# A change to a kernel

A Trainium2 kernel in raw Bass. Each change is traced through the code before it is run; then its result is given, and at the end why.

## The inputs

From the reference program:

~~~python
D_MODEL = 1024
BATCH = 1
SEQ = 256
DEPTH = 1
GRID_W = 64
CTX_LEN = 256
N_MIXERS = 2
MIXER_DELTA = 0
MIXER_HYENA = 1
N_DELTA_LAYERS = (DEPTH - MIXER_DELTA + N_MIXERS - 1) // N_MIXERS
N_HYENA_LAYERS = (DEPTH - MIXER_HYENA + N_MIXERS - 1) // N_MIXERS
EPS = 1e-6
DN_HEAD_DIM = 128
DN_HEADS = D_MODEL // DN_HEAD_DIM
DN_INNER = DN_HEADS * DN_HEAD_DIM
DN_CONV = 5
DN_CHUNK = 64
DN_CHUNK_LOG2 = 6
DN_PROJ = 4 * DN_INNER + 4 * DN_HEADS
HY_WIDTH = D_MODEL
HY_SHORT = 3
HY_BANDS = 16
HY_EMB = 1 + 2 * HY_BANDS
HY_FF = 64
HY_FAST = 0.3
HY_SLOW = 1.5
HY_TARGET = 1e-2
PEER_HEADS = 8
PEER_NKEYS = 128
PEER_EXPERTS = PEER_NKEYS * PEER_NKEYS
PEER_DK = 256
PEER_TOPK = 16
PEER_BLOCK = 128
DEPTH_2 = 2
D_MIX = D_MODEL
SSD_WIDTH = D_MIX // 2
SSD_HEAD_DIM = 64
SSD_HEADS = SSD_WIDTH // SSD_HEAD_DIM
SSD_GROUPS = 2
SSD_STATE = 64
SSD_CONV = 4
SSD_CONV_DIM = SSD_WIDTH + 2 * SSD_GROUPS * SSD_STATE
SSD_CHUNK = 128
DT_MIN = 0.001
DT_MAX = 0.1
HGRN_WIDTH = D_MIX // 4
def setup_inputs(seed=0):
    out = dict(first_inputs(seed))
    for name, value in second_inputs(seed + 1).items():
        if name != "x":
            out[name + "_2"] = value
    return out
def setup_inputs(seed=0):
    import zlib
    import numpy as np
    out = dict(_drawn_inputs(seed))
    spreads = {}
    factors = {'norm_g': 3.61,
     'dn_norm_g': 5.266,
     'norm_mix_g_2': 3.36,
     'norm_ffn_g_2': 3.298,
     'final_norm_g_2': 2.896,
     'conv_b_2': 6.155,
     'ssd_d_2': 2.807,
     'ssd_norm_g_2': 5.566,
     'hgrn_lower_bounds_2': 6.656,
     'hgrn_norm_g_2': 8.0,
     'b_grp_2': 6.705,
     'b_exp_2': 5.292}
    for name, (base, spread) in spreads.items():
        noise = np.random.default_rng([zlib.crc32(name.encode()), seed]).standard_normal(out[name].shape)
        drawn = base * np.exp(spread * noise) if base else spread * noise
        out[name] = jnp.asarray(drawn.astype(out[name].dtype))
    for name, factor in factors.items():
        out[name] = (out[name] * factor).astype(out[name].dtype)
    return out
~~~

## The kernel

This version passes the check below. Parts that the changes do not touch are left out, as marked.

~~~python
from contextlib import ExitStack
import numpy as np
import concourse.bass as bass
from concourse import mybir
F32 = mybir.dt.float32
U32 = mybir.dt.uint32
F32R = mybir.dt.float32r
ALU = mybir.AluOpType
ACT = mybir.ActivationFunctionType
AX = mybir.AxisListType.X
P = 128
T = 256
NT = T // P
D = 1024
KC = D // P
EPS = 1e-6
CW = 512
# ... lines 18 to 24 left out
PH, NK, TOPK = 8, 128, 16
LAYERS = 2
SSD_H, HG_H, RE_H, HD = 8, 4, 4, 64
TAPS2 = 4
GATE_FLOOR = 1e-30
NGRP, EPG, NEXP, FE = 4, 8, 32, 256
# ... lines 31 to 35 left out
    row, col = i[:, None], i[None, :]
# ... lines 37 to 49 left out
        half, size = 1 << lev, 2 << lev
# ... lines 51 to 61 left out
    half = HD // 2
# ... lines 63 to 67 left out
    lg = np.log1p(-np.exp2(-5.0 - np.arange(RE_H)))
# ... lines 69 to 77 left out
    out, at = [], {}
    n = 0
    for k, v in parts.items():
        at[k] = (n, v.shape[1])
# ... lines 82 to 85 left out
class Steps:
    def __init__(self, sem, names, base=0, done=None):
        self.sem, self.names, self.at = sem, names, {n: base + i + 1 for i, n in enumerate(names)}
        assert len(self.at) == len(names)
        self.n, self.base, self.done = 0, base, done if done is not None else [base]
    def mark(self, ins, name):
        assert self.names[self.n] == name, (self.n, self.names[self.n], name)
        assert self.done[0] == self.base + self.n
        self.done[0] += 1
        self.n += 1
        ins.then_inc(self.sem, 1)
    def wait(self, eng, name):
        eng.wait_ge(self.sem, self.at[name])
class Chain:
    def __init__(self, eng, sem):
        self.eng, self.sem, self.n = eng, sem, 0
# ... lines 102 to 105 left out
def bc(ap, axis, n):
    v = ap.unsqueeze(axis)
    shape = list(v.shape)
    shape[axis] = n
    return v.broadcast_to(shape)
def build(nc, io):
    ctx = ExitStack()
    with ctx:
        def sb(name, shape, dt=F32):
            return ctx.enter_context(nc.sbuf_tensor(name, shape, dt))
        def sem(name):
            return ctx.enter_context(nc.semaphore(name))
        WORDS = NRING * SLOT + 32768 + 3 * P + 2 * NT * D + D + 3 * T + 256 + 1536
        slab_at = (nc.sbuf_base + 31) // 32 * 32
        ring = sb("ring", [P, WORDS])
# ... lines 121 to 132 left out
        ident, ones, iota = cst[:, 0:P], cst[:, P:2 * P], cst[:, 2 * P:3 * P]
        X_at = taken[0]
        X = fixed(NT * D).rearrange("p (t d) -> p t d", t=NT)
        hT_at = taken[0]
        hT = fixed(KC * T).rearrange("p (k t) -> p k t", k=KC)
# ... lines 138 to 142 left out
        PS = ctx.enter_context(nc.psum_tensor("PS", [P, 8, 512], F32))
        def arena(off, *shape):
            n = int(np.prod(shape))
            v = ring[:, RB + off:RB + off + n]
            if len(shape) == 1:
                return v
            names = "abcd"[:len(shape)]
            return v.rearrange(f"p ({' '.join(names)}) -> p {' '.join(names)}",
                               **{names[i]: shape[i] for i in range(1, len(shape))})
        MOD = arena(26624, 6, D)
# ... lines 153 to 164 left out
        stream = []
# ... lines 166 to 196 left out
        GRP = 4
        CHUNK = GRP * CW
# ... lines 199 to 311 left out
                dv_s.mark(nc.vector.scalar_tensor_tensor(A, cols[:, :, 1, :], 1.0, bc(gcol, 1, 2), ALU.add, ALU.mult), "A")
# ... lines 313 to 351 left out
        def release_ring(after):
            k = [s[0] for s in stages].index(after) + 1
            stream.append(lambda sp: sp.wait_ge(s_bar, all_at(k - 1)))
        def out_norm_stage(tag, rows, rT, first, gain, tmp, pool, mods, sc, sh, dest, A, sq, HN, split=None, logits=None):
# ... lines 356 to 476 left out
                    dv_s.mark(V_.tensor_tensor(split[0][:, 1, 0], HN[:, 0], split[1][:, 0, 0], ALU.subtract), ("low", 0))
# ... lines 478 to 486 left out
        gate = arena(24576, NT, D)
# ... lines 488 to 658 left out
        V, K = ([(w, t, b) for b in range(2) for t in range(NQ)] for w in "vk")
# ... lines 660 to 774 left out
            c(D_.tensor_copy(Gc, tr_bank("G")[:, 0:64].rearrange("p (t c) -> p t c", t=NQ)))
            c(D_.tensor_copy(Gtot, tr_bank("G")[:, 64:128].rearrange("p (t c) -> p t c", t=NQ)))
# ... lines 777 to 816 left out
                    dn2_pe.mark(nc.tensor.matmul(PS[:, 1 + i % 2, :], pick, rn[:, i // 4 % 2, :], start=True, stop=True), ("bc", i))
# ... lines 818 to 852 left out
                    nc.tensor.matmul(tr_bank("G")[:, o:o + 8], MASK[m], g16[:, t, d * 8:d * 8 + 8], start=True, stop=True)
                ins = nc.tensor.matmul(tr_bank("G")[:, 64 + t * 16:80 + t * 16], ones, g16[:, t, :], start=True, stop=True)
# ... lines 855 to 870 left out
        HB = DN_BLOCK
# ... lines 872 to 1264 left out
                    dl_dv[d].mark(V.tensor_tensor(s, s, per_head(egl, d, gi), ALU.mult), (gi, "sg"))
# ... lines 1266 to 1269 left out
                    dl_dv[d].mark(V.tensor_tensor(s, s, wide(d, "ds"), ALU.add), (gi, "s"))
# ... lines 1271 to 1614 left out
        G = arena(0, NK, T)
        GQ = 4
        NHOT = 4
        hot = ring[:, 8192:12288].rearrange("p (b a q k) -> p b a q k", b=NHOT, a=2, q=GQ)
# ... lines 1619 to 1844 left out
        def tail_stage(tag, gain, off, final=None, mix=None, gb_mix=None, store=None, loaded=(), rows=None):
            tmp, sq2 = arena(off, CW), arena(off + 2 * D, D)
            two = final is not None and mix is not None
            A, HN = arena(12288 + D, D), arena(12288 + 4 * D, NT, D)
# ... lines 1849 to 1859 left out
            def four(bank):
# ... lines 1861 to 1996 left out
            else:
                s_out = sem("s_store")
                def sp_store(sp):
                    for t in range(NT):
                        dv_s.wait(sp, ("n", t))
                        sp.dma_start(store[t], X[:, t, :]).then_inc(s_out, 16)
# ... lines 2003 to 2010 left out
        s_next = [sem(f"l{layer}_next") for layer in range(LAYERS)]
        s_raw, raw_sum = [sem(f"e_raw{q}") for q in range(16)], [0] * 16
        s_fin, s_lin = sem("s_fin"), [sem(f"l{layer}_in") for layer in range(LAYERS)]
        def load_wdt(layer):
            stream.append(lambda sp: sp.dma_start(wdt_raw, io[f"w_dt{layer}"]).then_inc(s_lin[layer], 16))
        NSEG = 3
        SEG = ((0, 0), (0, 1), (1, 1))
        for layer in range(LAYERS):
            L = f"l{layer}_"
# ... lines 2020 to 2024 left out
            for s in (0, 1, 6, 2, 3, 5, 7):
                w = io[f"w_in{layer}"][s]
                ring_load(w if s != 3 else w.rearrange("p (k c) -> p k c", c=CW)[:, :, 0:T])
                if s == 6:
                    if layer:
                        stream.append(lambda sp: tails[0].wait(sp, ("x", 1, 1)))
# ... lines 2031 to 2062 left out
            MIX = hT.rearrange("p k t -> p (k t)").rearrange("p (t d) -> p t d", t=NT)
            def proj(L=L, layer=layer, first_in=first_in):
                s_in, s_lb = sem(L + "proj_in"), sem(L + "proj_lb")
# ... lines 2066 to 2070 left out
                lo_s = Steps(sem(L + "wlo"), list(range(NU)))
                s_whi, s_wuse, s_xhi, s_xlo = (sem(L + n) for n in ("whi", "wuse", "phi", "plo"))
# ... lines 2073 to 2184 left out
                def act(e, c):
                    A = nc.scalar
                    for u in range(NU):
                        if u < 4:
                            A.copy(xhi[:, 2 * u:2 * u + 2, :], hT[:, 2 * u:2 * u + 2, :]).then_inc(s_xhi, 1)
# ... lines 2190 to 2296 left out
            def mixers(L=L):
# ... lines 2298 to 2316 left out
                def compact(m):
                    for ch in range(NT):
                        for hp in range(2):
                            for j in range(4):
                                cols = slice(32 * j, 32 * j + 32)
                                for r in range(2):
# ... lines 2323 to 2330 left out
                                    ins = nc.tensor.matmul(PS[cols, bank + r, at:at + 32], a, b, start=True, stop=True,
                                                           tile_position=(HD * r, 32 * j))
                    return ins
                oT = arena(21940, KC, T)
                def values(seg, val, bank, heads):
# ... lines 2336 to 2346 left out
                def pe(e, c):
# ... lines 2348 to 2396 left out
                    for ch in range(NT):
                        for hp in range(2):
                            for r in range(2):
                                rows, at = slice(r * HD, r * HD + HD), (2 * ch + hp) * P
                                x6, x5 = EX[rows, 2 * hp + ch, 6, :], EX[rows, 2 * hp + ch, 5, :]
                                nc.tensor.matmul(PS[0:64, 4 + r, at + 64:at + P], x6[:, 0:64], x6[:, 64:P], start=True, stop=True,
                                                 tile_position=(HD * r, 0))
                                for b in (0, 64):
                                    ins = nc.tensor.matmul(PS[b:b + 32, 4 + r, at + b + 32:at + b + 64], x5[:, b:b + 32],
                                                           x5[:, b + 32:b + 64], start=True, stop=True,
                                                           tile_position=(HD * r, b))
# ... lines 2408 to 2418 left out
                    ac_s.wait(e, "big")
# ... lines 2420 to 2438 left out
                def act(e, c):
# ... lines 2440 to 2463 left out
                    pe_s.wait(e, "big")
# ... lines 2465 to 2502 left out
                def dve(e, c):
# ... lines 2504 to 2514 left out
                    for lev in range(LEVELS):
                        if lev in (0, 4):
                            ac_s.wait(e, ("ex", lev // 4, 3))
                        half, size = 1 << lev, 2 << lev
# ... lines 2519 to 2544 left out
                    def weights(g):
                        ac_s.wait(e, ("we", g))
                        w = WS[:, 4 * g:4 * g + 4].rearrange("p h a t -> p h (a t)")
                        dv_s.mark(V.tensor_tensor(w, w, bc(CBm[:, g, :], 1, 4), ALU.mult), ("W", g))
# ... lines 2549 to 2564 left out
                    for t in range(NT):
                        pe_s.wait(e, ("st", t))
# ... lines 2567 to 2594 left out
            s_rt = sem(L + "rt_in")
            def load_router(e, c, layer=layer, s_rt=s_rt, gain=load_gain(io[f"ng_ffn{layer}"])):
                w = ring[:, spare_at:spare_at + KC * 36].rearrange("p (k n) -> p k n", k=KC)
                e.dma_start(w, io[f"w_rt{layer}"].rearrange("p (k n) -> p k n", k=KC)).then_inc(s_rt, 16)
                e.dma_start(ring[:, spare_at + KC * 36:spare_at + (KC + 1) * 36],
                            io[f"b_rt{layer}"].unsqueeze(0).broadcast_to([P, 36])).then_inc(s_rt, 16)
# ... lines 2601 to 2610 left out
                return ins
            out_pe = out_norm_stage(L + "out", MIX, arena(18868, KC, T), first_wo2, MOD[:, 2, :], arena(21940, CW),
                                    pool=load_router, mods=2 + 2 * layer, sc=MOD[:, 4, :], sh=MOD[:, 3, :], dest=hT,
# ... lines 2614 to 2669 stand in the diff
                if len(shape) == 1:
                    return v
# ... lines 2672 to 2716 stand in the diff
                        mo_pe.wait(e, ("X", i))
                        mo_ac.mark(A.copy(xT[i % 2][:, 0:4, :], PS[:, 4, :].rearrange("p (k s) -> p k s", k=4)), ("xa", i))
                    mo_dv.wait(e, "x0")
# ... lines 2720 to 2725 stand in the diff
                        mo_ac.mark(A.activation(sg[i % 2], PS[:, i % 2, 0:FE], ACT.Silu), ("silu", i))
                        if i + 1 < NBLK:
                            x_half(i + 1)
                        mo_pe.wait(e, ("H", i))
# ... lines 2730 to 2732 left out
                def dve(e, c):
                    V = nc.vector
                    def v(lo, n):
                        return rr[:, lo:lo + n].rearrange("p (t k) -> p t k", t=NT)
                    def x_half(i):
                        mo_pe.wait(e, ("X", i))
# ... lines 2739 to 2765 stand in the diff
                    grp = lgt[:, :, 0:NGRP]
                    c(V.tensor_reduce(rr[:, 0:2], grp, AX, ALU.max))
                    mo_dv.mark(V.tensor_tensor(v(8, 8), grp, bc(rr[:, 0:2], 2, NGRP), ALU.subtract), "x0")
# ... lines 2769 to 2782 left out
                    mo_dv.mark(V.tensor_tensor(rr[:, 66:68], v(24, 16)[:, :, 1], v(24, 16)[:, :, 0], ALU.subtract), "x1")
# ... lines 2784 to 2786 left out
                    for t in range(NT):
                        ins = V.tensor_tensor(own[:, t].rearrange("p j (g x) -> p j g x", g=NGRP),
                                              v(16, 8)[:, t, :].unsqueeze(1).unsqueeze(3).broadcast_to([P, 2, NGRP, EPG]),
# ... lines 2790 to 2795 stand in the diff
                    V.tensor_tensor(rank[:, 1, :], rank[:, 1, :], total[:, 0, :], ALU.add)
                    c(V.scalar_tensor_tensor(key, key, float(NEXP), rev, ALU.mult, ALU.add))
                    def ranked(n):
                        s = key if n == 0 else left
                        m = best[:, 8 * n:8 * n + 8]
                        if n:
                            c(V.match_replace(left, best[:, 8 * n - 8:8 * n], key if n == 1 else left, NEG))
# ... lines 2803 to 2847 stand in the diff
                        if i:
                            y_rows_out(i - 1)
                    y_rows_out(NBLK - 1)
                    return mo_dv
                def pe(e, c):
# ... lines 2853 to 2875 stand in the diff
                        for k in range(KC):
                            ins = T_.transpose(PS[:, 4 + k // 4, k % 4 * P:(k % 4 + 1) * P], v[:, k, :], ident)
                        mo_pe.mark(ins, ("X", i))
# ... lines 2879 to 2899 stand in the diff
                            turn(i + 1)
# ... lines 2901 to 2915 stand in the diff
                        e.indirect_dma_start(out=xr[i % NXR], out_offset=None, in_=x_rows, in_offset=column(blocks[i][0], 1),
                                             bounds_check=T - 1, oob_is_err=False).then_inc(s_xg[i % NXR], 16)
                    def scatter(i):
                        mo_dv.wait(e, ("y", i))
# ... lines 2920 to 2949 stand in the diff
            if layer == LAYERS - 1:
                tail_stage(L + "moe_out", None, 20480, rows=(ybl, s_yl), final=GT, loaded=((s_next[1], 16),),
                           store=io["out"].rearrange("o (t p) d -> t p (o d)", p=P))
# ... lines 2953 to 2983 left out
def slots(w):
# ... lines 2985 to 3036 left out
    io = {k[3:]: nc.dram_tensor(k, v.shape, mybir.dt.from_np(v.dtype), kind="ExternalInput").ap()
          for k, v in arrays.items()}
# ... lines 3039 to 3042 left out
~~~

## The check

Each version is built for the chip and then run in the instruction-level simulator with its race detector on. The run must end, and the outputs must be finite and agree with the reference within bounds. A version can fail by a data race, a semaphore race, a deadlock, NaN or inf, wrong values, a read of memory that it has not written, or a refusal by the build. The simulator fills memory that was never written with NaN and refuses most reads of bytes that still belong to an earlier tile.

## Change 1, to the kernel above

~~~diff
--- before.py
+++ after.py
@@ -2614,56 +2614,59 @@
                                     A=arena(23552, D), sq=arena(25600, D), HN=arena(26624, NT, D),
                                     logits=router_logits)
             NXR, NRAW, CHW = 3, 16, SLOT // 2
-            NOWHERE = 65535.0
-            NTWO = 3
-            large = [(n,) for n in range(8)]
-            medium = [(8 + 2 * n, 9 + 2 * n) for n in range(4)]
-            small = [tuple(range(16 + 4 * n, 20 + 4 * n)) for n in range(4)]
-            items = [x for n in range(4) for x in (large[2 * n], small[n], large[2 * n + 1], medium[n])]
+            NOWHERE = 65536.0
+            STAT = 0
+            NTWO, NONE, NPAIR = 3, 7, 15
+            NRANK = NEXP - 1
+            big = [(n,) for n in range(NTWO)]
+            one = [(n,) for n in range(NTWO, NONE)]
+            pair = [(NONE + 2 * n, NONE + 2 * n + 1) for n in range(4)]
+            quad = [tuple(range(NPAIR + 4 * n, NPAIR + 4 * n + 4)) for n in range(4)]
+            items = [x for n in range(3) for x in (big[n], pair[n], quad[n], one[n])] + [one[3], pair[3], quad[3]]
             def block_of(ranks):
                 r = ranks[0]
-                return 2 * r if r < NTWO else NTWO + r if r < 8 else 11 + (r - 8) // 2 if r < 16 else 15 + (r - 16) // 4
+                return (4 * min(r, NTWO) + 2 * min(r, NONE) + min(r, NPAIR) + r) // 4
             blocks, final_block = [], {}
             for ranks in items:
                 n = 2 if ranks[0] < NTWO else 1
                 blocks += [(block_of(ranks) + j, ranks, j == 0) for j in range(n)]
                 final_block[ranks] = len(blocks) - 1
             NBLK = len(blocks)
-            chunks = [(r, kind, ranks) for ranks in items for kind in "ABD" for r in ranks]
+            chunks = [("st", kind, None) for kind in "ABD"] + [(r, kind, ranks) for ranks in items for kind in "ABD" for r in ranks]
             chunk_no = {(r, kind): n for n, (r, kind, ranks) in enumerate(chunks)}
-            chunk_at = []
+            chunk_at, FIRST_RAW = [], 6
             for n, (r, kind, ranks) in enumerate(chunks):
-                raw_sum[n % NRAW] += 16 if kind == "D" else 32
-                chunk_at.append(raw_sum[n % NRAW])
-            assert NBLK == 19 and sorted(b for b, ranks, first in blocks) == list(range(NBLK))
+                raw_sum[(n + FIRST_RAW) % NRAW] += 16 if kind == "D" else 32
+                chunk_at.append(raw_sum[(n + FIRST_RAW) % NRAW])
+            assert NBLK == 18 and sorted(b for b, ranks, first in blocks) == list(range(NBLK))
             raws = [ring[:, q * CHW:(q + 1) * CHW] for q in range(NRAW)]
             xr_all = arena(20480, NXR * D)
             xr = [xr_all[:, q * D:(q + 1) * D] for q in range(NXR)]
             xT = [arena(23552 + q * D, KC, P) for q in range(2)]
             yb = [arena(25600 + q * D, D) for q in range(2)]
             sg, hmid = [arena(28672 + q * FE, FE) for q in range(2)], [arena(29184 + q * FE, FE) for q in range(2)]
-            hTb = [ring[:, hT_at + q * FE:hT_at + (q + 1) * FE].rearrange("p (f s) -> p f s", f=2) for q in range(2)]
+            hTs = [arena(29696 + q * FE, 2, P) for q in range(2)]
+            hTb = [arena(30208 + q * FE, 2, P) for q in range(2)]
             HN = arena(26624, NT, D)
             ybl = arena(0, NT, 2, D)
-            s_xrow, s_tab = sem(L + "x_rows"), sem(L + "slot_table")
+            s_xrow = sem(L + "x_rows")
             s_xg, s_sc = [sem(L + f"x_gather{q}") for q in range(NXR)], [sem(L + f"y_scatter{q}") for q in range(2)]
             s_yl = [sem(L + f"y_load{t}") for t in range(NT)]
             x_rows = nc.dram_tensor(L + "x_rows_home", (T, D), F32).ap()
             y_rows = nc.dram_tensor(L + "y_rows_home", (2 * T, D), F32).ap()
-            table = nc.dram_tensor(L + "slot_table_home", (P * NBLK, 4), U32).ap()
-            mo_pe = Steps(sem(L + "moe_pe"), ["lg", "rank", ("X", 0)] +
+            mo_pe = Steps(sem(L + "moe_pe"), ["lg", ("sA", 0), "rank", ("sB", 0), ("sA", 1), ("sB", 1), "table", ("sH", 0), ("sD", 0),
+                                              ("sH", 1), ("X", 0), ("sD", 1)] +
                           [x for i in range(NBLK) for x in
                            ([("GA", i), ("G", i)] + ([("X", i + 1)] if i + 1 < NBLK else []) + ([("D", i - 1)] if i else []) +
                             [("H", i)])] + [("D", NBLK - 1)])
-            mo_ac = Steps(sem(L + "moe_act"), ["e0", "e1", ("xa", 0)] +
+            mo_ac = Steps(sem(L + "moe_act"), ["e0", "e1", "fill", ("ssilu", 0), ("ssilu", 1), ("shh", 0), ("shh", 1), ("xa", 0)] +
                           [x for i in range(NBLK) for x in
                            ([("silu", i)] + ([("xa", i + 1)] if i + 1 < NBLK else []) + [("hh", i)])])
-            mo_dv = Steps(sem(L + "moe_dve"), ["blank", "x0", "x1", "M", ("ord", 0), "slot", ("ord", 1), ("ord", 2), ("ord", 3), "ent",
-                                               ("xd", 0)] +
+            mo_dv = Steps(sem(L + "moe_dve"), ["x0", "x1", "M", ("ord", 0), ("ord", 1), "hot", ("ord", 2), ("ord", 3), "slot",
+                                               ("sh", 0), ("sh", 1), ("sy", 0), ("xd", 0), ("sy", 1)] +
                           [x for i in range(NBLK) for x in
                            ([("h", i)] + ([("xd", i + 1)] if i + 1 < NBLK else []) + ([("y", i - 1)] if i else []))] +
                           [("y", NBLK - 1)])
-            stream.append(lambda sp, out_pe=out_pe: out_pe.wait(sp, ("mm", 1, 1)))
             def spare(off, *shape):
                 n = int(np.prod(shape))
                 v = ring[:, spare_at + off:spare_at + off + n]
@@ -2672,45 +2675,61 @@
                 names = "abcd"[:len(shape)]
                 return v.rearrange(f"p ({' '.join(names)}) -> p {' '.join(names)}",
                                    **{names[i]: shape[i] for i in range(1, len(shape))})
+            NA = 2 * NT
             brt, before = spare(288, 36), spare(324, P)
             lgt, own, mine = spare(452, NT, 36), spare(524, NT, 2, NEXP), spare(652, NT, NEXP)
             r1, r2, rr = spare(716, NT, 4, 8), spare(780, NT, 8), spare(796, 200)
             rank, total = spare(996, NT, NEXP), spare(1060, NT, NEXP)
             key, left, best = spare(1124, NEXP), spare(1156, NEXP), spare(1188, NEXP)
             order = spare(1220, NEXP).bitcast(U32)
-            blank, entry = spare(1252, NBLK, 4), spare(1328, NT * 2, 4)
-            slots = spare(1344, NBLK, 4)
-            small_sums = spare(1420, 64)
-            def load_experts(sp, layer=layer, mo_pe=mo_pe, mo_dv=mo_dv, order=order, raws=raws, chunks=chunks, NRAW=NRAW,
+            values, lost = spare(1252, NA, 3), spare(1264, 2 * NBLK)
+            where, weight_of = spare(1300, 2 * NBLK).bitcast(U32), spare(1336, NBLK)
+            ws, rev = spare(1354, NT), spare(1356, NEXP)
+            small_sums = spare(1388, 80)
+            srow, slost, swhere = spare(1468, NT), spare(1470, NT), spare(1472, NT).bitcast(U32)
+            hot_slot, hot_block = yb[0][:, 0:NA * P].rearrange("p (a s) -> p a s", a=NA), yb[1][:, 0:NA * NBLK].rearrange("p (a b) -> p a b", a=NA)
+            hot_values = yb[1][:, 128:128 + NA * 3 * NBLK].rearrange("p (a f b) -> p a f b", a=NA, f=3)
+            def load_chunk(sp, n, gate, up, down, raws=raws, chunks=chunks, NRAW=NRAW, FIRST_RAW=FIRST_RAW):
+                q, kind = (n + FIRST_RAW) % NRAW, chunks[n][1]
+                if kind == "D":
+                    sp.dma_start(raws[q].rearrange("p (k n) -> p k n", k=2), down.rearrange("(k p) n -> p k n", p=P)).then_inc(s_raw[q], 16)
+                else:
+                    half = slice(0, CHW // 2) if kind == "A" else slice(CHW // 2, CHW)
+                    for g, w in enumerate((gate, up)):
+                        sp.dma_start(raws[q][:, g * CHW // 2:(g + 1) * CHW // 2], w[:, half]).then_inc(s_raw[q], 16)
+            def load_static(sp, layer=layer, load_chunk=load_chunk, STAT=STAT):
+                for n in range(3):
+                    load_chunk(sp, n, *(io[f"w_{what}{layer}"][STAT] for what in ("gate", "up", "down")))
+            def load_experts(sp, layer=layer, mo_pe=mo_pe, mo_dv=mo_dv, order=order, chunks=chunks, NRAW=NRAW, load_chunk=load_chunk,
                              final_block=final_block, y_rows=y_rows, ybl=ybl, s_sc=s_sc, s_yl=s_yl, NBLK=NBLK):
                 at = {}
-                def weights(kind, r):
-                    return io[f"w_{kind}{layer}"][bass.ds(at[r], 1)].rearrange("o a b -> (o a) b")
                 for n, (r, kind, ranks) in enumerate(chunks):
+                    if r == "st":
+                        continue
                     if n >= NRAW:
                         was, what, of = chunks[n - NRAW]
-                        mo_pe.wait(sp, ({"A": "GA", "B": "G", "D": "D"}[what], final_block[of]))
+                        if was == "st":
+                            mo_pe.wait(sp, ("s" + what, 1))
+                        else:
+                            mo_pe.wait(sp, ({"A": "GA", "B": "G", "D": "D"}[what], final_block[of]))
                     if r not in at:
                         mo_dv.wait(sp, ("ord", r // 8))
                         at[r] = sp.value_load(order[0:1, r:r + 1], min_val=0, max_val=NEXP - 1)
-                    if kind == "D":
-                        sp.dma_start(raws[n % NRAW].rearrange("p (k n) -> p k n", k=2),
-                                     weights("down", r).rearrange("(k p) n -> p k n", p=P)).then_inc(s_raw[n % NRAW], 16)
-                    else:
-                        half = slice(0, CHW // 2) if kind == "A" else slice(CHW // 2, CHW)
-                        for g, what in enumerate(("gate", "up")):
-                            sp.dma_start(raws[n % NRAW][:, g * CHW // 2:(g + 1) * CHW // 2],
-                                         weights(what, r)[:, half]).then_inc(s_raw[n % NRAW], 16)
+                    load_chunk(sp, n, *(io[f"w_{what}{layer}"][bass.ds(at[r], 1)].rearrange("o a b -> (o a) b")
+                                        for what in ("gate", "up", "down")))
                     if n == 2 * NRAW:
                         row = io[f"ng_mix{layer + 1}"] if layer + 1 < LAYERS else io["final2"]
                         sp.dma_start(GT, row.unsqueeze(0).broadcast_to([P, D])).then_inc(s_next[layer], 16)
                 for q in range(2):
-                    sp.wait_ge(s_sc[q], 16 * ((NBLK + 1 - q) // 2))
+                    sp.wait_ge(s_sc[q], 16 * ((NBLK + 1 - q) // 2 + 1))
                 back = y_rows.rearrange("(j t p) d -> p t j d", j=2, t=NT)
                 for t in range(NT):
                     sp.dma_start(ybl[:, t], back[:, t]).then_inc(s_yl[t], 16)
+            release_ring(L + "mixers")
+            stream.append(load_static)
+            stream.append(lambda sp, out_pe=out_pe: out_pe.wait(sp, ("mm", 1, 1)))
             def experts(L=L, mo_pe=mo_pe, mo_ac=mo_ac, mo_dv=mo_dv, router_logits=router_logits, s_rt=s_rt, chunk_at=chunk_at,
-                        s_xrow=s_xrow, s_tab=s_tab, s_xg=s_xg, s_sc=s_sc, x_rows=x_rows, y_rows=y_rows, table=table):
+                        s_xrow=s_xrow, s_xg=s_xg, s_sc=s_sc, x_rows=x_rows, y_rows=y_rows):
                 def act(e, c):
                     A = nc.scalar
                     def x_half(i):
@@ -2720,6 +2739,15 @@
                     mo_ac.mark(A.activation(rr[:, 8:16], rr[:, 8:16], ACT.Exp), "e0")
                     mo_dv.wait(e, "x1")
                     mo_ac.mark(A.activation(rr[:, 66:68], rr[:, 66:68], ACT.Exp), "e1")
+                    for q in range(NXR):
+                        ins = A.copy(xr[q], HN[:, 0, :])
+                    mo_ac.mark(ins, "fill")
+                    for t in range(NT):
+                        mo_pe.wait(e, ("sB", t))
+                        mo_ac.mark(A.activation(sg[t], PS[:, 4 + t, 0:FE], ACT.Silu), ("ssilu", t))
+                    for t in range(NT):
+                        mo_pe.wait(e, ("sH", t))
+                        mo_ac.mark(A.copy(hTs[t], PS[:, 6, t * FE:t * FE + FE].rearrange("p (f s) -> p f s", f=2)), ("shh", t))
                     x_half(0)
                     for i in range(NBLK):
                         mo_pe.wait(e, ("G", i))
@@ -2739,27 +2767,23 @@
                         mo_dv.mark(V.tensor_copy(xT[i % 2][:, 4:8, :], PS[:, 5, :].rearrange("p (k s) -> p k s", k=4)), ("xd", i))
                     def y_rows_out(i):
                         mo_pe.wait(e, ("D", i))
-                        if i >= 2:
-                            e.wait_ge(s_sc[i % 2], 16 * (i // 2))
+                        e.wait_ge(s_sc[i % 2], 16 * (i // 2 + 1))
                         mo_dv.mark(V.tensor_tensor(yb[i % 2], PS[:, 2:4, :].rearrange("p n d -> p (n d)"), MOD[:, 5, :], ALU.mult),
                                    ("y", i))
+                    pcol = small_sums[:, 0:1]
+                    kown, rown, pown, low, mid, su, sb_u, sb_f, sa_f = (small_sums[:, 4 + 4 * n:8 + 4 * n] for n in range(9))
+                    su, sb_u = su.bitcast(U32), sb_u.bitcast(U32)
+                    gate2, odds, least, product2 = small_sums[:, 40:42], small_sums[:, 42:44], small_sums[:, 44:46], small_sums[:, 48:52]
+                    tok, row, weight = (values[:, :, f].rearrange("p (t j) -> p t j", t=NT) for f in (1, 0, 2))
                     scratch = rr[:, 0:P]
-                    pcol = small_sums[:, 0:1]
-                    tok, row = (small_sums[:, 4 * n:4 * n + 4].rearrange("p (t j) -> p t j", t=NT) for n in (1, 2))
-                    rev = spare(1484, NEXP)
-                    V.memset(blank, NOWHERE)
                     c(V.tensor_tensor(scratch, ident, iota, ALU.mult))
-                    V.tensor_copy(blank[:, :, 0:2].bitcast(U32), blank[:, :, 0:2])
-                    V.memset(entry, 0.0)
+                    V.tensor_scalar(rev, iota[:, 0:NEXP], -1.0, float(NEXP - 1), ALU.mult, ALU.add)
                     c(V.tensor_reduce(pcol, scratch, AX, ALU.add))
-                    V.tensor_scalar(rev, iota[:, 0:NEXP], -1.0, float(NEXP - 1), ALU.mult, ALU.add)
-                    mo_dv.mark(V.memset(blank[:, :, 2:4], 0.0), "blank")
+                    V.memset(rev[:, STAT:STAT + 1], -4.0 * NEXP * T)
+                    c(V.tensor_scalar_add(pcol, pcol, 1.0))
                     c(V.scalar_tensor_tensor(tok, bc(iota[:, 0:2], 2, 2), float(P), pcol.unsqueeze(2).broadcast_to([P, 2, 2]),
                                              ALU.mult, ALU.add))
                     c(V.scalar_tensor_tensor(row, bc(iota[:, 0:2], 1, 2), float(T), tok, ALU.mult, ALU.add))
-                    eu = entry.bitcast(U32).rearrange("p (t j) w -> p t j w", t=NT)
-                    V.tensor_copy(eu[:, :, :, 0], row)
-                    c(V.tensor_copy(eu[:, :, :, 1], tok))
                     e.wait_ge(s_rt, 48)
                     mo_pe.wait(e, "lg")
                     c(V.tensor_tensor(lgt, PS[:, 0, 0:72].rearrange("p (t k) -> p t k", t=NT), bc(brt, 1, NT), ALU.add))
@@ -2790,6 +2814,15 @@
                                               bc(two[:, t], 2, NGRP), ALU.mult)
                     c(ins)
                     mo_dv.mark(V.tensor_tensor(mine, own[:, :, 0, :], own[:, :, 1, :], ALU.add), "M")
+                    mo_ac.wait(e, "e0")
+                    c(V.tensor_reduce(rr[:, 4:6], v(8, 8), AX, ALU.add))
+                    mo_ac.wait(e, "e1")
+                    c(V.tensor_copy(odds, rr[:, 66:68]))
+                    V.reciprocal(gate2, rr[:, 4:6])
+                    c(V.tensor_scalar_add(least, odds, 1.0))
+                    c(V.reciprocal(least, least))
+                    c(V.tensor_tensor(weight[:, :, 0], least, gate2, ALU.mult))
+                    c(V.tensor_tensor(weight[:, :, 1], weight[:, :, 0], odds, ALU.mult))
                     mo_pe.wait(e, "rank")
                     c(V.tensor_copy(spare(996, 4 * NEXP), PS[:, 1, 0:4 * NEXP]))
                     c(V.tensor_tensor(key, total[:, 0, :], total[:, 1, :], ALU.add))
@@ -2803,45 +2836,54 @@
                         c(V.max(m, s))
                         mo_dv.mark(V.max_index(order[:, 8 * n:8 * n + 8], m, s), ("ord", n))
                     ranked(0)
+                    ranked(1)
                     four = own.rearrange("p t j x -> p (t j) x")
-                    prod = rr[:, 0:NT * 2 * NEXP].rearrange("p (a x) -> p a x", x=NEXP)
-                    kown, rown, pown, low, mid = (small_sums[:, 12 + 4 * n:16 + 4 * n] for n in range(5))
-                    mo_ac.wait(e, "e0")
-                    c(V.tensor_reduce(rr[:, 4:6], v(8, 8), AX, ALU.add))
-                    c(V.tensor_copy(small_sums[:, 40:42], rr[:, 4:6]))
-                    mo_ac.wait(e, "e1")
-                    c(V.tensor_copy(small_sums[:, 42:44], rr[:, 66:68]))
-                    c(V.tensor_tensor(prod, four, bc(key, 1, NT * 2), ALU.mult))
+                    prod = rr[:, 0:NA * NEXP].rearrange("p (a x) -> p a x", x=NEXP)
+                    c(V.tensor_tensor(prod, four, bc(key, 1, NA), ALU.mult))
                     c(V.tensor_reduce(kown, prod, AX, ALU.add))
-                    c(V.tensor_tensor(prod, bc(key, 1, NT * 2), bc(kown, 2, NEXP), ALU.is_gt))
+                    c(V.tensor_tensor(prod, bc(key, 1, NA), bc(kown, 2, NEXP), ALU.is_gt))
                     c(V.tensor_reduce(pown, prod, AX, ALU.add))
                     c(V.tensor_tensor(prod.rearrange("p (t j) x -> p t j x", t=NT), own, bc(rank, 2, 2), ALU.mult))
                     c(V.tensor_reduce(rown, prod, AX, ALU.add))
-                    c(V.tensor_scalar(low, pown, 3.0, 2.0, ALU.min, ALU.mult))
-                    V.tensor_scalar(mid, pown, 16.0, None, ALU.min)
-                    c(V.scalar_tensor_tensor(low, pown, 8.0, low, ALU.min, ALU.add))
-                    c(V.scalar_tensor_tensor(low, low, 2.0, mid, ALU.mult, ALU.add))
-                    c(V.tensor_tensor(low, low, pown, ALU.add))
+                    V.tensor_scalar(mid, pown, float(NONE), 2.0, ALU.min, ALU.mult)
+                    c(V.scalar_tensor_tensor(low, pown, float(NPAIR), pown, ALU.min, ALU.add))
+                    c(V.tensor_tensor(low, low, mid, ALU.add))
+                    c(V.tensor_scalar(mid, pown, float(NTWO), 4.0, ALU.min, ALU.mult))
+                    c(V.tensor_tensor(low, low, mid, ALU.add))
                     c(V.scalar_tensor_tensor(low, low, 32.0, rown, ALU.mult, ALU.add))
-                    su, sa, sb_, at = (small_sums[:, 44 + 4 * n:48 + 4 * n].bitcast(U32) for n in range(4))
                     c(V.tensor_copy(su, low))
-                    V.tensor_scalar(sa, su, P - 1, None, ALU.bitwise_and)
-                    c(V.tensor_scalar(sb_, su, 7, None, ALU.logical_shift_right))
-                    mo_dv.mark(V.scalar_tensor_tensor(at, sa, float(NBLK), sb_, ALU.mult, ALU.add), "slot")
-                    for n in (1, 2, 3):
-                        ranked(n)
-                    gate2, odds = small_sums[:, 40:42], small_sums[:, 42:44]
-                    c(V.reciprocal(gate2, gate2))
-                    c(V.tensor_scalar_add(small_sums[:, 60:62], odds, 1.0))
-                    c(V.reciprocal(small_sums[:, 60:62], small_sums[:, 60:62]))
-                    weight = entry.rearrange("p (t j) w -> p t j w", t=NT)
-                    c(V.tensor_tensor(weight[:, :, 0, 2], small_sums[:, 60:62], gate2, ALU.mult))
-                    mo_dv.mark(V.tensor_tensor(weight[:, :, 1, 2], weight[:, :, 0, 2], odds, ALU.mult), "ent")
-                    x_half(0)
-                    e.wait_ge(s_tab, 16 * 6)
+                    c(V.tensor_scalar(sb_u, su, 7, None, ALU.logical_shift_right))
+                    c(V.tensor_copy(sb_f, sb_u))
+                    mo_ac.wait(e, "fill")
+                    e.wait_ge(s_xrow, 16)
+                    V.tensor_tensor(hot_block, bc(iota[:, 0:NBLK], 1, NA), bc(sb_f, 2, NBLK), ALU.is_equal)
+                    c(V.scalar_tensor_tensor(sa_f, sb_f, -float(P), low, ALU.mult, ALU.add))
+                    V.tensor_tensor(hot_slot, bc(iota, 1, NA), bc(sa_f, 2, P), ALU.is_equal)
+                    mo_dv.mark(V.tensor_tensor(hot_values, bc(hot_block, 2, 3), bc(values, 3, NBLK), ALU.mult), "hot")
+                    ranked(2)
+                    ranked(3)
+                    for f, total_of in ((2, ws), (0, srow)):
+                        c(V.tensor_tensor(product2, own[:, :, :, STAT].rearrange("p t j -> p (t j)"), values[:, :, f], ALU.mult))
+                        c(V.tensor_reduce(total_of, product2.rearrange("p (t j) -> p t j", t=NT), AX, ALU.add))
+                    c(V.tensor_scalar(slost, srow, 0.0, NOWHERE, ALU.is_equal, ALU.mult))
+                    c(V.scalar_tensor_tensor(swhere, srow, -1.0, slost, ALU.add, ALU.add))
+                    mo_pe.wait(e, "table")
+                    V.tensor_copy(weight_of, PS[:, 7, 2 * NBLK:3 * NBLK])
+                    c(V.tensor_scalar(lost, PS[:, 7, 0:2 * NBLK], 0.0, NOWHERE, ALU.is_equal, ALU.mult))
+                    mo_dv.mark(V.scalar_tensor_tensor(where, PS[:, 7, 0:2 * NBLK], -1.0, lost, ALU.add, ALU.add), "slot")
+                    for t in range(NT):
+                        mo_ac.wait(e, ("ssilu", t))
+                        mo_dv.mark(V.scalar_tensor_tensor(hmid[t], PS[:, 4 + t, FE:2 * FE], ws[:, t:t + 1], sg[t], ALU.mult, ALU.mult),
+                                   ("sh", t))
+                    for t in range(NT):
+                        if t:
+                            x_half(0)
+                        mo_pe.wait(e, ("sD", t))
+                        mo_dv.mark(V.tensor_tensor(yb[t], PS[:, 2 * t:2 * t + 2, :].rearrange("p n d -> p (n d)"), MOD[:, 5, :], ALU.mult),
+                                   ("sy", t))
                     for i, (b, ranks, first) in enumerate(blocks):
                         mo_ac.wait(e, ("silu", i))
-                        mo_dv.mark(V.scalar_tensor_tensor(hmid[i % 2], PS[:, i % 2, FE:2 * FE], slots[:, b, 2:3], sg[i % 2],
+                        mo_dv.mark(V.scalar_tensor_tensor(hmid[i % 2], PS[:, i % 2, FE:2 * FE], weight_of[:, b:b + 1], sg[i % 2],
                                                           ALU.mult, ALU.mult), ("h", i))
                         if i + 1 < NBLK:
                             x_half(i + 1)
@@ -2853,23 +2895,40 @@
                     T_ = nc.tensor
                     def landed(r, kind):
                         n = chunk_no[r, kind]
-                        e.wait_ge(s_raw[n % NRAW], chunk_at[n])
-                        return raws[n % NRAW]
+                        q = (n + FIRST_RAW) % NRAW
+                        e.wait_ge(s_raw[q], chunk_at[n])
+                        return raws[q]
                     def strips(ranks):
                         w = P // len(ranks)
                         return [(r, slice(q * w, q * w + w), (0, q * w) if q or w < P else None) for q, r in enumerate(ranks)]
+                    def gate_up_part(kind, ranks, bank, x):
+                        w = {r: landed(r, kind).rearrange("p (g k f) -> p g k f", g=2, k=4) for r in ranks}
+                        for j in range(4):
+                            k = j + 4 * (kind == "B")
+                            for r, cols, at in strips(ranks):
+                                ins = T_.matmul(PS[cols, bank, :].rearrange("p (g f) -> p g f", g=2), x[:, k, cols],
+                                                w[r][:, :, j, :], start=k == 0, stop=k == KC - 1, tile_position=at)
+                        return ins
+                    def down_part(ranks, bank, h):
+                        w = {r: landed(r, "D").rearrange("p (f n) -> p f n", f=2) for r in ranks}
+                        for f in range(2):
+                            for n2 in range(2):
+                                for r, cols, at in strips(ranks):
+                                    ins = T_.matmul(PS[cols, bank + n2, :], h[:, f, cols], w[r][:, f, n2 * CW:(n2 + 1) * CW],
+                                                    start=f == 0, stop=f == 1, tile_position=at)
+                        return ins
+                    def flip_hidden(t):
+                        for f in range(2):
+                            ins = T_.transpose(PS[:, 6, t * FE + f * P:t * FE + (f + 1) * P], hmid[t][:, f * P:(f + 1) * P], ident)
+                        return ins
                     def gate_up(i):
                         b, ranks, first = blocks[i]
                         mo_ac.wait(e, ("xa", i))
                         mo_dv.wait(e, ("xd", i))
+                        if i == 0:
+                            mo_dv.wait(e, ("sy", 0))
                         for kind in "AB":
-                            w = {r: landed(r, kind).rearrange("p (g k f) -> p g k f", g=2, k=4) for r in ranks}
-                            for j in range(4):
-                                k = j + 4 * (kind == "B")
-                                for r, cols, at in strips(ranks):
-                                    ins = T_.matmul(PS[cols, i % 2, :].rearrange("p (g f) -> p g f", g=2), xT[i % 2][:, k, cols],
-                                                    w[r][:, :, j, :], start=k == 0, stop=k == KC - 1, tile_position=at)
-                            mo_pe.mark(ins, ("GA" if kind == "A" else "G", i))
+                            mo_pe.mark(gate_up_part(kind, ranks, i % 2, xT[i % 2]), ("GA" if kind == "A" else "G", i))
                     def turn(i):
                         e.wait_ge(s_xg[i % NXR], 16 * (i // NXR + 1))
                         v = xr[i % NXR].rearrange("p (c k) -> p k c", k=KC)
@@ -2879,21 +2938,33 @@
                     def down(i):
                         b, ranks, first = blocks[i]
                         mo_ac.wait(e, ("hh", i))
-                        if i:
-                            mo_dv.wait(e, ("y", i - 1))
-                        w = {r: landed(r, "D").rearrange("p (f n) -> p f n", f=2) for r in ranks}
-                        for f in range(2):
-                            for n2 in range(2):
-                                for r, cols, at in strips(ranks):
-                                    ins = T_.matmul(PS[cols, 2 + n2, :], hTb[i % 2][:, f, cols], w[r][:, f, n2 * CW:(n2 + 1) * CW],
-                                                    start=f == 0, stop=f == 1, tile_position=at)
-                        mo_pe.mark(ins, ("D", i))
+                        mo_dv.wait(e, ("y", i - 1) if i else ("sy", 1))
+                        mo_pe.mark(down_part(ranks, 2, hTb[i % 2]), ("D", i))
+                    def static_part(kind, t):
+                        mo_pe.mark(gate_up_part(kind, ("st",), 4 + t, hT[:, :, t * P:(t + 1) * P]), ("s" + kind, t))
                     mo_pe.mark(router_logits(e, 1), "lg")
+                    static_part("A", 0)
                     mo_dv.wait(e, "M")
                     T_.matmul(PS[:, 1, 0:2 * NEXP], before, mine.rearrange("p t x -> p (t x)"), start=True, stop=True)
                     mo_pe.mark(T_.matmul(PS[:, 1, 2 * NEXP:4 * NEXP], ones, mine.rearrange("p t x -> p (t x)"), start=True, stop=True),
                                "rank")
+                    static_part("B", 0)
+                    static_part("A", 1)
+                    static_part("B", 1)
+                    mo_dv.wait(e, "hot")
+                    for a in range(NA):
+                        ins = T_.matmul(PS[:, 7, 0:3 * NBLK], hot_slot[:, a, :], hot_values[:, a].rearrange("p f b -> p (f b)"),
+                                        start=a == 0, stop=a == NA - 1)
+                    mo_pe.mark(ins, "table")
+                    mo_dv.wait(e, ("sh", 0))
+                    mo_pe.mark(flip_hidden(0), ("sH", 0))
+                    mo_ac.wait(e, ("shh", 0))
+                    mo_pe.mark(down_part(("st",), 0, hTs[0]), ("sD", 0))
+                    mo_dv.wait(e, ("sh", 1))
+                    mo_pe.mark(flip_hidden(1), ("sH", 1))
                     turn(0)
+                    mo_ac.wait(e, ("shh", 1))
+                    mo_pe.mark(down_part(("st",), 2, hTs[1]), ("sD", 1))
                     for i in range(NBLK):
                         gate_up(i)
                         if i + 1 < NBLK:
@@ -2901,15 +2972,12 @@
                         if i:
                             down(i - 1)
                         mo_dv.wait(e, ("h", i))
-                        for f in range(2):
-                            ins = T_.transpose(PS[:, 6, i % 2 * FE + f * P:i % 2 * FE + (f + 1) * P], hmid[i % 2][:, f * P:(f + 1) * P],
-                                               ident)
-                        mo_pe.mark(ins, ("H", i))
+                        mo_pe.mark(flip_hidden(i % 2), ("H", i))
                     down(NBLK - 1)
                     return mo_pe
                 def pool(e, c):
-                    def column(b, w):
-                        return bass.IndirectOffsetOnAxis(ap=slots.bitcast(U32)[:, b, w:w + 1], axis=0)
+                    def column(b, f):
+                        return bass.IndirectOffsetOnAxis(ap=where[:, f * NBLK + b:f * NBLK + b + 1], axis=0)
                     def gather(i):
                         if i >= NXR:
                             mo_pe.wait(e, ("X", i - NXR))
@@ -2920,30 +2988,22 @@
                         e.indirect_dma_start(out=y_rows, out_offset=column(blocks[i][0], 0), in_=yb[i % 2], in_offset=None,
                                              bounds_check=2 * T - 1, oob_is_err=False).then_inc(s_sc[i % 2], 16)
                     e.dma_start(x_rows.rearrange("(t p) d -> p t d", p=P), HN).then_inc(s_xrow, 16)
-                    c(nc.gpsimd.memset(xr_all, 0.0))
-                    mo_dv.wait(e, "blank")
-                    whole = table.rearrange("(p n) w -> p (n w)", p=P)
-                    e.dma_start(whole, blank.bitcast(U32).rearrange("p n w -> p (n w)")).then_inc(s_tab, 16)
-                    e.wait_ge(s_tab, 16)
-                    mo_dv.wait(e, "ent")
-                    at = small_sums[:, 56:60].bitcast(U32)
-                    for a in range(2 * NT):
-                        e.indirect_dma_start(out=table, out_offset=bass.IndirectOffsetOnAxis(ap=at[:, a:a + 1], axis=0),
-                                             in_=entry.bitcast(U32)[:, a, :], in_offset=None, bounds_check=P * NBLK - 1,
-                                             oob_is_err=False).then_inc(s_tab, 16)
-                    e.wait_ge(s_tab, 16 * 5)
-                    e.dma_start(slots.bitcast(U32).rearrange("p n w -> p (n w)"), whole).then_inc(s_tab, 16)
-                    e.wait_ge(s_tab, 16 * 6)
                     e.wait_ge(s_xrow, 16)
+                    mo_ac.wait(e, "fill")
+                    mo_dv.wait(e, "slot")
                     for i in range(NXR):
                         gather(i)
+                    for t in range(NT):
+                        mo_dv.wait(e, ("sy", t))
+                        e.indirect_dma_start(out=y_rows, out_offset=bass.IndirectOffsetOnAxis(ap=swhere[:, t:t + 1], axis=0), in_=yb[t],
+                                             in_offset=None, bounds_check=2 * T - 1, oob_is_err=False).then_inc(s_sc[t], 16)
                     for i in range(NBLK + 2):
                         if i + NXR < NBLK:
                             gather(i + NXR)
                         if i >= 2:
                             scatter(i - 2)
                     for q in range(2):
-                        e.wait_ge(s_sc[q], 16 * ((NBLK + 1 - q) // 2))
+                        e.wait_ge(s_sc[q], 16 * ((NBLK + 1 - q) // 2 + 1))
                 stage(L + "experts", pe=pe, act=act, dve=dve, pool=pool)
             stream.append(load_experts)
             experts()
~~~

### Trace

**Step 1. Hunk list.**
- Tables: NBLK 19→18, a static expert STAT=0 with three chunks, 31 ranked experts, and raw slots rotated by FIRST_RAW=6.
- Buffers: `hTb` moves from hT to arena 30208; `hTs` is new at 29696; `s_tab` and `table` go.
- Steps lists get sA, sB, sD, sH, sh, sy, ssilu, shh, fill, hot, table.
- Spare: `values`, `where`, `weight_of`, `ws`, `srow`, `swhere`; `hot_*` overlay `yb`.
- SP: `load_chunk`; `load_static` is issued after the mixers release.
- ACT: fill copies, static silu and copies.
- DVE: ids with +1, earlier gate weights, one-hots, static products; the s_sc waits grow by one.
- PE: helpers, static matmuls (banks 4, 5, 6, 0-3), table in bank 7.
- Pool: the table DMAs go; two static scatters come in.

**Step 2. Counts.** Ranks: big 0-2, one 3-6, pair 7-14, quad 15-30, so 31 ranks, 93 chunks plus 3 = 96. Blocks: 6+4+4+4 = 18, which the assert wants. `block_of`: r=0→0; r=2→(8+4+2+2)/4=4; r=3→(12+6+3+3)/4=6; r=7→(12+14+7+7)/4=10; r=15→(12+14+15+15)/4=14; r=27→17. Capacity: 512 assignments in all, so rank 3 has at most 128, rank 7 at most 64, rank 15 at most 32, and each fits its strip.

**Step 3. The static expert in the ranking.** `rev[STAT]` is -32768, and its count times 32 adds at most 8192, so its key is below every other and `pown` is 31. Then low = (15+31+14+12)*32 + rown = 2304+rown, block 18 or 19. Does that enter the table? `hot_block` compares with iota 0..17, so no. NEG is not printed; if it exceeded this key only rank 31 would be wrong, and no chunk uses rank 31.

**Step 4. Indices.** `tok` is 1..256 and `row` 1..512. An empty place gives 0 - 1 + 65536 = 65535, past both bounds; a filled one gives the id. Columns are row 0-17, token 18-35, weight 36-53, matching `column(b, 0)`, `column(b, 1)` and `PS[:, 7, 2 * NBLK:3 * NBLK]`. Four matmuls accumulate with start only at a=0. `hot_values` has shape [P,4,3,18] on both inputs. Static `srow` is treated alike. Every (token, j) row of y_rows is therefore written, by a block or by a static scatter.

**Step 5. Spare offsets.** values 1252-1264, lost to 1300, where to 1336, weight_of to 1354, ws to 1356, rev to 1388, small_sums to 1468, srow, slost and swhere to 1474. Within small_sums the nine vectors end at 40, gate2 at 42, odds at 44, least at 46, product2 sits at 48-52. No overlap; the old code reached 1516.

**Step 6. DVE hazards.** Is `rev` overwritten in order? The tensor_scalar comes before a chained reduce, then the memset. `hot_block` is followed by chained `sa_f` before it is read. `mid` is separated by chained `low`. `weight` needs `gate2`, issued before two chained ops. e0 and e1 are waited before their reads, and x1 and M come before these waits, so no cycle.

**Step 7. Overlays.** yb[1] is arena 26624, which is HN[:,0]. Its readers are the x_rows DMA and ACT's fill. DVE has `mo_ac.wait(e, "fill")` and `e.wait_ge(s_xrow, 16)` before the one-hots. The later ("sy", t) writes over one-hots come after the wait on "table". hTs and hTb take 29696-30720, which is MOD[:,3]; its use as `sh` is in the preceding stage, and MOD[:,5] at 31744 is untouched. The next layer's load of MOD is left out.

**Step 8. PSUM.** Bank 4 is written by sA0/sB0 and bank 5 by sA1/sB1; ACT reads after sB, DVE after ssilu. turn(0) rewrites 4 and 5 after PE waited on ("sh", 1), which lies behind both ssilu. Bank 6: sH0, then shh0 waited before sH1; ("shh", 1) waited before flip_hidden for block 0. Banks 0 and 1: sD0 comes after shh0, behind the DVE reads of lg and rank; gate_up(0) waits ("sy", 0). Banks 2 and 3: sD1, then down(0) waits ("sy", 1). Bank 7 is read after "table" and not written again.

**Step 9. Mark order.** PE code gives lg, sA0, rank, sB0, sA1, sB1, table, sH0, sD0, sH1, X0, sD1, as listed. ACT: e0, e1, fill, ssilu 0/1, shh 0/1, xa0. DVE: ord0, ord1, hot, ord2, ord3, slot, sh0, sh1, sy0, xd0, sy1. All agree.
Could X0 lock? gather(0) needs s_xrow, fill and slot only. Pool stands on sy1 before gather(3), and sy1 needs only X0 and sD1.

**Step 10. Slot reuse.** q=(n+6)%16. Chunks 16, 17, 18 replace static ones and wait sA1, sB1, sD1. Chunk 19 replaces 3 and waits GA of block 1. Quad0 (i=3) needs 12-19 for gate/up, and 20-23 for down at i=4: waits G1, D1, GA2, all earlier. Middle: quad1 at i=8 needs up to 43 (GA6), while 45 waits D6, done at i=7. Last: quad3 at i=17, chunks 88-91 wait GA14, G14, D14, GA15; 93 waits D15, done at i=16. No cycle. Each slot has six chunks, and `chunk_at` uses the same q as `landed`.

**Step 11. Scatter semaphores.** y(0) waits s_sc[0]≥16, the static scatter; y(2) waits 32. The end waits 16*(9+1)=160 on both, equal to nine block scatters plus one. All 16 must arrive for completion, as the Trainium skill's DMA page says of the full increment, and each increment is behind the former one. yb is not rewritten early.

**Step 12. Reuse of hmid and sg.** h(0) writes hmid[0] after DVE waited ("sD", 0), later than sH0. silu(0) follows G0, and PE had waited both sh. The two h transposes go to separate buffers.

**Step 13. Early load.** Static chunks occupy halves 6, 7, 8 of the ring while the out stage still runs, ordered only by the mixers release. Whether Wo2 sits there depends on `ring_load` and `first_wo2`, which are left out.

**Step 14. Feature order.** turn uses "p (c k) -> p k c", so xT[:,k] holds features 8c+k. Static matmuls take hT[:,k] with the same weights. Is hT in that order? The write of `dest` is left out, as is the host packing of w_rt. Nothing printed contradicts it, so this stays open. The first hT reader of this stage, router_logits(e, 1), is unchanged; moving hTb out of hT keeps it intact.

**Step 15. Weighing.** Counts, indices, mark order and bank handovers all close. The riskiest new access is the one-hot write over HN, closed by the "fill" and s_xrow waits. Two points rest on unseen lines: the ring halves of the early load (a possible race) and the feature order of hT (possible wrong values). The forecast is a pass.

Verdict before the run: it passes the check (chance of passing: 77 in 100).

### Result

The version passed the check. It also gave the right result on a Trainium2 chip.

## Why change 1 passed

A near version produced NaN or inf:

~~~text
NonfiniteError: l0_y_rows_home has 13312 nan elements, 5.078125%
~~~

From that version to this one:

~~~diff
--- before.py
+++ after.py
@@ -2687,4 +2687,5 @@
             ws, rev = spare(1354, NT), spare(1356, NEXP)
             small_sums = spare(1388, 80)
+            srow, slost, swhere = spare(1468, NT), spare(1470, NT), spare(1472, NT).bitcast(U32)
             hot_slot, hot_block = yb[0][:, 0:NA * P].rearrange("p (a s) -> p a s", a=NA), yb[1][:, 0:NA * NBLK].rearrange("p (a b) -> p a b", a=NA)
             hot_values = yb[1][:, 128:128 + NA * 3 * NBLK].rearrange("p (a f b) -> p a f b", a=NA, f=3)
@@ -2721,5 +2722,5 @@
                         sp.dma_start(GT, row.unsqueeze(0).broadcast_to([P, D])).then_inc(s_next[layer], 16)
                 for q in range(2):
-                    sp.wait_ge(s_sc[q], 16 * ((NBLK + 1 - q) // 2))
+                    sp.wait_ge(s_sc[q], 16 * ((NBLK + 1 - q) // 2 + 1))
                 back = y_rows.rearrange("(j t p) d -> p t j d", j=2, t=NT)
                 for t in range(NT):
@@ -2767,6 +2768,5 @@
                     def y_rows_out(i):
                         mo_pe.wait(e, ("D", i))
-                        if i >= 2:
-                            e.wait_ge(s_sc[i % 2], 16 * (i // 2))
+                        e.wait_ge(s_sc[i % 2], 16 * (i // 2 + 1))
                         mo_dv.mark(V.tensor_tensor(yb[i % 2], PS[:, 2:4, :].rearrange("p n d -> p (n d)"), MOD[:, 5, :], ALU.mult),
                                    ("y", i))
@@ -2863,6 +2863,9 @@
                     ranked(2)
                     ranked(3)
-                    c(V.tensor_tensor(product2.rearrange("p (t j) -> p t j", t=NT), own[:, :, :, STAT], weight, ALU.mult))
-                    c(V.tensor_reduce(ws, product2.rearrange("p (t j) -> p t j", t=NT), AX, ALU.add))
+                    for f, total_of in ((2, ws), (0, srow)):
+                        c(V.tensor_tensor(product2, own[:, :, :, STAT].rearrange("p t j -> p (t j)"), values[:, :, f], ALU.mult))
+                        c(V.tensor_reduce(total_of, product2.rearrange("p (t j) -> p t j", t=NT), AX, ALU.add))
+                    c(V.tensor_scalar(slost, srow, 0.0, NOWHERE, ALU.is_equal, ALU.mult))
+                    c(V.scalar_tensor_tensor(swhere, srow, -1.0, slost, ALU.add, ALU.add))
                     mo_pe.wait(e, "table")
                     V.tensor_copy(weight_of, PS[:, 7, 2 * NBLK:3 * NBLK])
@@ -2879,6 +2882,4 @@
                         mo_dv.mark(V.tensor_tensor(yb[t], PS[:, 2 * t:2 * t + 2, :].rearrange("p n d -> p (n d)"), MOD[:, 5, :], ALU.mult),
                                    ("sy", t))
-                        mo_dv.wait(e, ("sy", t))
-                        c(V.tensor_tensor(X[:, t, :], X[:, t, :], yb[t], ALU.add))
                     for i, (b, ranks, first) in enumerate(blocks):
                         mo_ac.wait(e, ("silu", i))
@@ -2993,4 +2994,8 @@
                     for i in range(NXR):
                         gather(i)
+                    for t in range(NT):
+                        mo_dv.wait(e, ("sy", t))
+                        e.indirect_dma_start(out=y_rows, out_offset=bass.IndirectOffsetOnAxis(ap=swhere[:, t:t + 1], axis=0), in_=yb[t],
+                                             in_offset=None, bounds_check=2 * T - 1, oob_is_err=False).then_inc(s_sc[t], 16)
                     for i in range(NBLK + 2):
                         if i + NXR < NBLK:
@@ -2999,5 +3004,5 @@
                             scatter(i - 2)
                     for q in range(2):
-                        e.wait_ge(s_sc[q], 16 * ((NBLK + 1 - q) // 2))
+                        e.wait_ge(s_sc[q], 16 * ((NBLK + 1 - q) // 2 + 1))
                 stage(L + "experts", pe=pe, act=act, dve=dve, pool=pool)
             stream.append(load_experts)
~~~

The place most easily broken is the read-back of `y_rows`, because the static expert no longer has a block. Step 4's rule decides it, and it comes from the code. `ybl[:, t]` loads every row for both choices, so each (token, choice) row needs a writer. For tokens routed to expert `STAT`, `pown` is 31, so their place is block 18 or 19 and `hot_block`, which covers 0 to 17, drops them. Their rows are written only by the static scatter: `srow` picks the row id, `swhere` is that id or 65535, and `bounds_check=2 * T - 1` skips the latter.

The near version added `yb[t]` to `X` instead and had no static scatter. Its message names `l0_y_rows_home` with 13312 NaN elements, which is 13 rows of 1024. The 5.078125% fits 262144 elements, the 256 rows of one `back[:, t]` load, so likely 13 static assignments fell in that half of the tokens. The message does not name the access. These rows stayed unwritten, and the simulator fills such memory with NaN.

The counts follow the extra scatter. `y_rows_out` waits `16 * (i // 2 + 1)` before refilling `yb`, and both ends wait 160: nine block scatters and one static one for each semaphore. That the full increment means landed data is what the Trainium skill's DMA page states.

The trace in hindsight. The forecast was right. Step 4 decided it, with "Every (token, j) row of y_rows is therefore written, by a block or by a static scatter", on top of Step 3's block 18 or 19. Step 11's 16, 32 and 160 recount correctly. Step 2's block numbers and Step 10's chunk numbers also recount correctly. 

Two doubts rested on left-out lines. Step 13 asked which ring halves are free during the early static load, and Step 14 asked for the feature order of `hT`. The race detector reported nothing for the first in this run, and the values agreed with the reference for the second. The correct chip output fits both but does not prove the order in Step 13.

To carry over. When one case is taken out of a routed table and computed apart, list every row that the later read-back loads and name its writer. Then recount each wait on the semaphore that the added scatter shares.
